# A change to a kernel

A Trainium2 kernel in Tile. Each change is traced through the code before it is run; then its result is given, and at the end why.

## The inputs

From the reference program:

~~~python
D_MODEL = 1024
BATCH = 1
SEQ = 1024
DEPTH = 1
MLSTM_HEADS = 4
MLSTM_HEAD_DIM = 256
MLSTM_WIDTH = MLSTM_HEADS * MLSTM_HEAD_DIM
MLSTM_CHUNK = 128
N_GATE_COLS = 4 * MLSTM_HEADS
LRU_WIDTH = D_MODEL
LRU_BLOCKS = 8
LRU_BLOCK_DIM = LRU_WIDTH // LRU_BLOCKS
LRU_C = 8.0
CONV_WIDTH = 4
CONV_PAD = (2, 1)
PEER_HEADS = 8
PEER_N_KEYS = 128
PEER_N_EXPERTS = PEER_N_KEYS * PEER_N_KEYS
PEER_QUERY_DIM = 256
PEER_HALF = PEER_QUERY_DIM // 2
PEER_TOPK = 16
PEER_TOKEN_BLOCK = 128
EPS = 1e-6
IN_SPLIT_SIZES = (MLSTM_WIDTH, MLSTM_WIDTH, N_GATE_COLS, LRU_WIDTH, LRU_WIDTH, 2 * D_MODEL)
D_IN = MLSTM_WIDTH * 2 + N_GATE_COLS + LRU_WIDTH * 2 + 2 * D_MODEL
kernel_name = "hybrid_mlstm_rglru_peer_encoder"
~~~

The reference program's inputs, by name, type and shape:

~~~text
x: float32 [1, 1024, 1024]
norm1_g: float32 [1, 1024]
w_in: float32 [1, 1024, 6160]
b_gates: float32 [1, 16]
mlstm_conv_w: float32 [1, 4, 1024]
mlstm_conv_b: float32 [1, 1024]
mlstm_w_q: float32 [1, 4, 256, 256]
mlstm_w_k: float32 [1, 4, 256, 256]
mlstm_w_v: float32 [1, 4, 256, 256]
mlstm_norm_g: float32 [1, 1024]
lru_conv_w: float32 [1, 4, 1024]
lru_conv_b: float32 [1, 1024]
lru_w_r: float32 [1, 2, 8, 128, 128]
lru_b_r: float32 [1, 2, 1024]
lru_w_i: float32 [1, 2, 8, 128, 128]
lru_b_i: float32 [1, 2, 1024]
lru_lambda: float32 [1, 2, 1024]
w_branch_mlstm: float32 [1, 1024, 1024]
w_branch_lru: float32 [1, 1024, 1024]
w_out: float32 [1, 1024, 1024]
norm2_g: float32 [1, 1024]
peer_w_q: float32 [1, 1024, 2048]
peer_sub_keys: float32 [1, 8, 2, 128, 128]
peer_u: float32 [1, 16384, 1024]
peer_v: float32 [1, 16384, 1024]
final_norm_g: float32 [1024]
~~~

## The kernel

This version passes the check below. Parts that the changes do not touch are left out, as marked.

~~~python
import itertools
from contextlib import ExitStack
import numpy as np
import concourse.bass as bass
import concourse.tile as tile
from concourse import mybir
F32 = mybir.dt.float32
F32R = mybir.dt.float32r
F16 = mybir.dt.float16
I32 = mybir.dt.int32
U32 = mybir.dt.uint32
AF = mybir.ActivationFunctionType
OP = mybir.AluOpType
AX = mybir.AxisListType
PSUM = bass.MemoryType.PSUM
DRAM = bass.MemoryType.DRAM
D = 1024
S = 1024
NB = 8
H = 4
HD = 256
NC = 8
EPS = 1e-6
NEG = -1.0e30
FMIN = -3.0e38
V_G1, V_MCW, V_MCB, V_MNG = 0, 8, 40, 48
V_LCW, V_LCB, V_BR, V_BI, V_LAM, V_G2, V_BG = 56, 88, 96, 112, 128, 144, 152
NV = 153
class K:
    def __init__(self, tc, A, out, dbg=None):
        self.tc, self.nc, self.A, self.out = tc, tc.nc, A, out
        self.dbg = dbg or {}
        self.uid = 0
    def name(self, p="t"):
        self.uid += 1
        return f"{p}{self.uid}"
    def u(self, dt=F32, w=None):
        t = self.pool.tile([128, w or self.pool_w], dt, name=self.name("u"), tag="u")
        return t
    def x(self, dt=F32):
        return self.pool.tile([128, 1024], dt, name=self.name("x"), tag="x", bufs=self.x_bufs)
    def ps(self):
        return self.pp.tile([128, 512], F32, name=self.name("ps"), tag="ps")
    def small(self, shape, dt=F32, tag="s", bufs=2):
        return self.sp.tile(list(shape), dt, name=self.name("s"), tag=tag, bufs=bufs)
    def const(self, shape, dt=F32):
        return self.cp.tile(list(shape), dt, name=self.name("c"))
    def mconst(self, shape, dt=F32):
        return self.sp.tile(list(shape), dt, name=self.name("c"), tag=self.name("mc"), bufs=1)
    def dram(self, shape, dt=F32):
        return self.dp.tile(list(shape), dt, name=self.name("d"))
    def sub(self, eng, out, a, b):
        (self.nc.vector if eng == "v" else self.nc.gpsimd).tensor_tensor(out, a, b, op=OP.subtract)
    def split(self, src, hi, lo, eng="v"):
        self.nc.scalar.activation(hi, src, AF.Copy)
        self.sub(eng, lo, src, hi.bitcast(F32))
    def mm3(self, out, w, m, first=True, last=True):
        (wh, wl), (mh, ml) = w, m
        mm = self.nc.tensor.matmul
        mm(out, wh, mh, start=first, stop=False)
        mm(out, wh, ml, start=False, stop=False)
        mm(out, wl, mh, start=False, stop=last)
    def ws_plan(self, items):
        self.ws_items = items
        self.ws_raw, self.ws_hl = {}, {}
        self.ws_nl = self.ws_ns = self.ws_i = 0
    def ws_load(self, upto):
        while self.ws_nl <= min(upto, len(self.ws_items) - 1):
            key, srcs, w, eng = self.ws_items[self.ws_nl]
            raw = self.wp.tile([128, 1024], F32, name=self.name("wr"), tag="raw", bufs=3)
            o = 0
            for s_ap, n in srcs:
                self.nc.sync.dma_start(raw[:, o:o + n], s_ap)
                o += n
            self.ws_raw[self.ws_nl] = raw
            self.ws_nl += 1
    def ws_split(self, upto):
        while self.ws_ns <= min(upto, len(self.ws_items) - 1):
            key, srcs, w, eng = self.ws_items[self.ws_ns]
            self.ws_load(self.ws_ns)
            raw = self.ws_raw.pop(self.ws_ns)
            hi = self.wp.tile([128, 1024], F32R, name=self.name("wh"), tag="hi", bufs=2)
            lo = self.wp.tile([128, 1024], F32R, name=self.name("wl"), tag="lo", bufs=2)
            self.split(raw[:, :w], hi[:, :w], lo[:, :w], eng)
            self.ws_hl[self.ws_ns] = (hi, lo)
            self.ws_ns += 1
    def ws_get(self, key):
        i = self.ws_i
        assert self.ws_items[i][0] == key, (self.ws_items[i][0], key)
        self.ws_i += 1
        self.ws_load(i + 2)
        self.ws_split(i + 1)
        return self.ws_hl.pop(i)
    def setup(self):
        nc = self.nc
        jp = self.mconst([128, 128], I32)
        nc.gpsimd.iota(jp, pattern=[[1, 128]], base=0, channel_multiplier=-1)
        self.ident = self.const([128, 128])
        nc.vector.tensor_scalar(self.ident, jp, 0.0, None, op0=OP.is_equal)
# ... lines 100 to 110 left out
        nc.sync.dma_start(self.pv, self.A["pvec"])
    def vec(self, base, i=0):
        return self.pv[:, base + i:base + i + 1]
    def stage_a(self):
        nc, A = self.nc, self.A
# ... lines 116 to 132 left out
        for h in range(2):
            p = self.ps()
            for i in range(4):
                dg = self.small([128, 128], tag="dgs", bufs=2)
                nc.vector.tensor_scalar(dg, self.ident, rs[:, h * 4 + i:h * 4 + i + 1], None, op0=OP.mult)
                nc.tensor.matmul(p[:, i * 128:i * 128 + 128], self.ones, dg, start=True, stop=True)
            rr.append(p)
        self.hh = [self.hp.tile([128, S], F32R, name=f"hh{d}") for d in range(NB)]
        self.hl = [self.hp.tile([128, S], F32R, name=f"hl{d}") for d in range(NB)]
# ... lines 142 to 147 left out
    def proj(self, blk):
        wh, wl = self.ws_get(("in", blk))
        p2 = [self.ps(), self.ps()]
        for h in range(2):
            c = slice(h * 512, h * 512 + 512)
            for db in range(NB):
                w = slice(db * 128, db * 128 + 128)
                self.mm3(p2[h], (wh[:, w], wl[:, w]), (self.hh[db][:, c], self.hl[db][:, c]), db == 0, db == NB - 1)
        return p2
    def lru_prep(self):
        nc = self.nc
        lam = self.pv[:, V_LAM:V_LAM + 16]
        self.sp8 = self.mconst([128, 2, 16])
        neg = self.small([128, 16], tag="q16", bufs=8)
        nc.vector.tensor_scalar(neg, lam, -1.0, None, op0=OP.mult)
        r = self.softplus(neg, [128, 16])
        nc.vector.tensor_scalar(self.sp8[:, 0], r, -8.0, None, op0=OP.mult)
        nc.vector.tensor_scalar(self.sp8[:, 1], r, 8.0, None, op0=OP.mult)
    def softplus(self, y, shape):
        nc = self.nc
        tg = "q" + str(shape[1])
        mk = lambda: self.small(shape, tag=tg, bufs=8)
        z, s, s2, p = mk(), mk(), mk(), mk()
        nc.scalar.activation(z, y, AF.Abs)
        nc.scalar.activation(z, z, AF.Exp, scale=-1.0)
        nc.vector.tensor_scalar(s, z, 2.0, None, op0=OP.add)
        nc.vector.reciprocal(s, s)
# ... lines 175 to 184 left out
    def conv(self, dst, src, wbase, bbase, blk):
        nc = self.nc
        nc.scalar.activation(dst[:, :S], src[:, 0:S], AF.Identity, scale=self.vec(wbase, blk), bias=self.vec(bbase, blk))
        for j in range(1, 4):
            nc.vector.scalar_tensor_tensor(dst[:, :S], src[:, j:j + S], self.vec(wbase, 8 * j + blk), dst[:, :S],
                                           op0=OP.mult, op1=OP.add)
    def pad_evac(self, p2):
        nc = self.nc
        x = self.u()
        nc.gpsimd.memset(x[:, 0:2], 0.0)
        nc.gpsimd.memset(x[:, S + 2:S + 3], 0.0)
        for h in range(2):
            nc.scalar.activation(x[:, 2 + h * 512:2 + h * 512 + 512], p2[h], AF.Copy)
        return x
    def lru1(self, n):
        nc = self.nc
        x = self.pad_evac(self.proj(16 + n))
        g2 = self.proj(24 + n)
        gl = self.u()
        for h in range(2):
            nc.scalar.activation(gl[:, h * 512:h * 512 + 512], g2[h], AF.Gelu)
        xc = self.u()
        self.conv(xc, x, V_LCW, V_LCB, n)
        xh, xl = self.u(F32R), self.u(F32R)
        self.split(xc[:, :S], xh[:, :S], xl[:, :S])
        self.lru_st = (gl, xc, xh, xl)
# ... lines 211 to 213 left out
        wh, wl = self.ws_get(("lru", n))
# ... lines 215 to 248 left out
    def spill(self, dst, blk, y):
        hi, lo = self.u(F32R), self.u(F32R)
        self.split(y[:, :S], hi[:, :S], lo[:, :S])
        self.nc.gpsimd.dma_start(dst[0, blk], hi[:, :S].bitcast(F32))
        self.nc.gpsimd.dma_start(dst[1, blk], lo[:, :S].bitcast(F32))
# ... lines 254 to 262 left out
        gp = p[:, :128].rearrange("p (c g) -> p c g", g=16)
# ... lines 264 to 269 left out
    def gates_b(self):
        nc = self.nc
        p = self.ps()
        for d in range(2):
            nc.tensor.matmul(p[:, d * 32:d * 32 + 32], self.tri[:, d], self.nlf[:, d * 32:d * 32 + 32], start=True, stop=True)
        self.bcum = self.mconst([128, 64])
        nc.vector.tensor_scalar(self.bcum, p[:, :64], -1.0, None, op0=OP.mult)
        self.bias = self.mconst([128, 64])
        nc.vector.tensor_tensor(self.bias, self.icol.rearrange("p d c h -> p (d c h)"), self.bcum, op=OP.subtract)
# ... lines 279 to 311 left out
    def gates_e(self):
# ... lines 313 to 317 left out
        R = self.small([64, 128], tag="R", bufs=1)
        nc.vector.tensor_scalar(R, self.cm, mc, -1.0, op0=OP.max, op1=OP.mult)
        W = self.small([64, 128], tag="W", bufs=1)
# ... lines 321 to 365 left out
        wh, wl = self.ws_get(("qk", h))
# ... lines 367 to 379 left out
        wh, wl = self.ws_get(("v", h))
# ... lines 381 to 394 left out
    def bc_rows(self, src, d, h):
        return bass.AP(tensor=src.tensor, offset=src.offset + (d * 32 + h) * 128, ap=[[0, 128], [4 * 128, NC], [1, 128]])
    def ml_core(self, h, st):
# ... lines 398 to 419 left out
        for g in range(2):
# ... lines 421 to 428 left out
            for c2 in range(2):
# ... lines 430 to 434 left out
                for i in range(2):
                    c = g * 4 + c2 * 2 + i
                    for d in range(2):
                        nc.scalar.activation(kw[d][g][:, (c % 4) * 256:(c % 4) * 256 + 256], p[:, i * 256:i * 256 + 256],
                                             AF.Copy, scale=col(self.wst, d, c))
        ht = [self.u(), self.u()]
        hv = lambda c: ht[c // 4][:, (c % 4) * 256:(c % 4) * 256 + 256]
        Cs = [None, None]
        seen = set()
        for i in range(NC):
            for d in range(2):
                c = i if d == 0 else NC - 1 - i
                t = slice(c * 128, c * 128 + 128)
                pn = self.ps()
                if i > 0:
                    for e in range(2):
                        nc.tensor.matmul(pn[:, 0:257], qs[d][e][:, t], Cs[d][:, e], start=e == 0, stop=False)
                nc.tensor.matmul(pn[:, 0:257], E[d][:, c], vv[c // 4][:, c % 4, 0:257], start=i == 0, stop=True)
                if i < NC - 1:
                    cn = self.small([128, 2, 257], tag=f"C{d}", bufs=2)
                    for e in range(2):
                        pc = self.ps()
                        nc.tensor.matmul(pc[:, 0:257], kw[d][c // 4][:, (c % 4) * 256 + e * 128:(c % 4) * 256 + e * 128 + 128],
                                         vv[c // 4][:, c % 4, 0:257], start=True, stop=True)
                        if i == 0:
                            nc.vector.tensor_copy(cn[:, e], pc[:, 0:257])
                        else:
                            nc.vector.scalar_tensor_tensor(cn[:, e], Cs[d][:, e], col(self.decay, d, c), pc[:, 0:257],
                                                           op0=OP.mult, op1=OP.add)
# ... lines 464 to 468 left out
                if c not in seen:
                    seen.add(c)
                    nc.scalar.activation(hv(c), pn[:, 0:256], AF.Copy, scale=r)
                else:
                    nc.vector.scalar_tensor_tensor(hv(c), pn[:, 0:256], r, hv(c), op0=OP.mult, op1=OP.add)
        return ht
    def ml_o(self, h):
        nc = self.nc
        so = []
        for e in range(2):
            p2 = self.proj(8 + 2 * h + e)
            t = self.u()
            for hf in range(2):
                nc.scalar.activation(t[:, hf * 512:hf * 512 + 512], p2[hf], AF.Sigmoid)
            so.append(t)
        return so
    def ml_out(self, h, ht, so):
# ... lines 486 to 497 left out
        for e in range(2):
# ... lines 499 to 505 left out
            self.spill(self.ym_d, 2 * h + e, y)
    def mg(self, blk):
        nc = self.nc
        p2 = self.proj(32 + blk)
        t = self.u()
        for hf in range(2):
            nc.scalar.activation(t[:, hf * 512:hf * 512 + 512], p2[hf], AF.Sigmoid)
        nc.gpsimd.dma_start(self.mg_d[blk], t[:, :S])
    def mixers(self):
        plan = []
        inw = lambda b: plan.append((("in", b), [(self.A["win"][b], 1024)], 1024, "v"))
        seq = []
        for n in range(NB + 1):
            if n < NB:
                seq += [("lru1", n)]
            if n == 0:
                seq += [("ga",)]
            if n > 0:
                seq += [("lru2", n - 1)]
            if 1 <= n <= 5:
                seq += [("g" + "bcdef"[n - 1],)]
            if n == NB - 1:
                seq += [("x", 0)]
        seq += [("mg", 0), ("mg", 1)]
        for h in range(H):
            seq += [("qkv", h)]
            seq += [("x", h + 1)] if h < H - 1 else [("mg", 14), ("mg", 15)]
            seq += [("core", h), ("o", h), ("mg", 2 + 3 * h), ("out", h), ("mg", 3 + 3 * h), ("mg", 4 + 3 * h)]
        for s_ in seq:
            if s_[0] == "lru1":
                inw(16 + s_[1])
                inw(24 + s_[1])
            elif s_[0] == "lru2":
                n = s_[1]
                plan.append((("lru", n), [(self.A["lwr"][n], 256), (self.A["lwi"][n], 256)], 512, "v"))
            elif s_[0] == "ga":
                inw(48)
            elif s_[0] == "x":
                inw(2 * s_[1])
                inw(2 * s_[1] + 1)
            elif s_[0] == "o":
                inw(8 + 2 * s_[1])
                inw(9 + 2 * s_[1])
            elif s_[0] == "mg":
                inw(32 + s_[1])
            elif s_[0] == "qkv":
# ... lines 552 to 556 left out
        st = {}
        for s_ in seq:
            o = s_[0]
            if o == "lru1":
                self.lru1(s_[1])
                st["l", s_[1]] = self.lru_st
            elif o == "lru2":
                self.lru2(s_[1], st.pop(("l", s_[1])))
            elif o[0] == "g" and len(o) == 2:
                getattr(self, "gates_" + o[1])()
            elif o == "x":
                st["x", s_[1]] = self.ml_x(s_[1])
            elif o == "qkv":
                self.ml_qkv(s_[1], st["x", s_[1]])
            elif o == "core":
                st["h", s_[1]] = self.ml_core(s_[1], st.pop(("x", s_[1])))
            elif o == "o":
                st["o", s_[1]] = self.ml_o(s_[1])
            elif o == "out":
                self.ml_out(s_[1], st.pop(("h", s_[1])), st.pop(("o", s_[1])))
            elif o == "mg":
                self.mg(s_[1])
    def merge_items(self, g):
        A = self.A
        e = lambda i: "v" if i % 3 else "p"
        it = []
        for nm, n in (("bm", 8), ("bl", 8), ("wo", 8), ("wq", 16)):
            it += [((nm, g, i), [(A[nm][i], 1024)], 1024, e(i)) for i in range(n)]
        return it
    def load_hl(self, src, t0, T):
        r = []
        for i in range(4):
            pr = []
            for hl in range(2):
                t = self.u(F32R)
                self.nc.sync.dma_start(t[:, :2 * T].bitcast(F32).rearrange("p (c t) -> p c t", t=T),
                                       src[hl, 2 * i:2 * i + 2, :, t0:t0 + T].rearrange("c p t -> p c t"))
                pr.append(t)
            r.append(pr)
        return lambda cb, hl: r[cb // 2][hl][:, (cb % 2) * T:(cb % 2) * T + T]
    def merge(self, g, b0, nb):
        nc = self.nc
        T, t0 = nb * 128, b0 * 128
        pair = lambda lst, d: lst[d // 2][:, (d % 2) * T:(d % 2) * T + T]
        y = self.load_hl(self.ym_d, t0, T)
        mt = []
        for d in range(NB):
# ... lines 604 to 606 left out
            nc.sync.dma_start(gt[:, :T], self.mg_d[d, :, t0:t0 + T])
            wh, wl = self.ws_get(("bm", g, d))
            p = self.ps()[:, :T]
            for cb in range(NB):
                w = slice(cb * 128, cb * 128 + 128)
                self.mm3(p, (wh[:, w], wl[:, w]), (y(cb, 0), y(cb, 1)), cb == 0, cb == NB - 1)
            nc.vector.tensor_tensor(pair(mt, d), p, gt[:, :T], op=OP.mult)
            yield
        y = self.load_hl(self.yl_d, t0, T)
        mh, ml = [], []
        for d in range(NB):
# ... lines 618 to 621 left out
            nc.sync.dma_start(gt[:, :T], self.mg_d[8 + d, :, t0:t0 + T])
            wh, wl = self.ws_get(("bl", g, d))
            p = self.ps()[:, :T]
            for cb in range(NB):
                w = slice(cb * 128, cb * 128 + 128)
                self.mm3(p, (wh[:, w], wl[:, w]), (y(cb, 0), y(cb, 1)), cb == 0, cb == NB - 1)
            nc.vector.tensor_tensor(gt[:, :T], p, gt[:, :T], op=OP.mult)
            nc.vector.tensor_tensor(pair(mt, d), pair(mt, d), gt[:, :T], op=OP.add)
            self.split(pair(mt, d), pair(mh, d), pair(ml, d))
            yield
        x1, pss, pend = [], self.ps()[:, :T], None
        for d in range(NB):
# ... lines 634 to 636 left out
            nc.sync.dma_start(xt[:, :T], self.A["xT"][d, :, t0:t0 + T])
            wh, wl = self.ws_get(("wo", g, d))
            p = self.ps()[:, :T]
            for cb in range(NB):
                w = slice(cb * 128, cb * 128 + 128)
                self.mm3(p, (wh[:, w], wl[:, w]), (pair(mh, cb), pair(ml, cb)), cb == 0, cb == NB - 1)
            if pend is not None:
                nc.tensor.matmul(pss, self.ones, pend, start=d == 1, stop=False)
            nc.vector.tensor_tensor(pair(x1, d), p, xt[:, :T], op=OP.add)
            nc.scalar.activation(xt[:, :T], pair(x1, d), AF.Square)
            pend = xt[:, :T]
            yield
        for b in range(nb):
            xn = self.u()
            for hf in range(2):
                p = self.ps()
                for i in range(4):
                    nc.tensor.transpose(p[:, i * 128:i * 128 + 128], pair(x1, hf * 4 + i)[:, b * 128:b * 128 + 128], self.ident)
                nc.scalar.activation(xn[:, hf * 512:hf * 512 + 512], p, AF.Copy)
            nc.sync.dma_start(self.x1_d[b0 + b], xn[:, :D])
        nc.tensor.matmul(pss, self.ones, pend, start=False, stop=True)
        rr = self.u()[:, :T]
        nc.vector.tensor_scalar(rr, pss, 1.0 / D, EPS, op0=OP.mult, op1=OP.add)
# ... lines 660 to 662 left out
        for d in range(4):
            hh.append(self.u(F32R))
            hl.append(self.u(F32R))
        qh = lambda d: (pair(hh, d), pair(hl, d))
        for d in range(NB):
            t = pair(x1, d)
            nc.vector.scalar_tensor_tensor(t, t, self.vec(V_G2, d), rr, op0=OP.mult, op1=OP.mult)
            self.split(t, *qh(d))
            if d % 2 and b0 < self.ND:
                n = min(nb, self.ND - b0) * 128
                for i, hx in enumerate((hh, hl)):
                    nc.sync.dma_start(self.h2t_d[i, d - 1:d + 1, :, t0:t0 + n].rearrange("c p t -> p c t"),
                                      hx[d // 2][:, :2 * T].bitcast(F32).rearrange("p (c t) -> p c t", t=T)[:, :, :n])
        yield
        qt = []
        for c in range(16):
            if c % 2 == 0:
                qt.append(self.u())
            wh, wl = self.ws_get(("wq", g, c))
            p = self.ps()[:, :T]
            for d in range(NB):
                w = slice(d * 128, d * 128 + 128)
                self.mm3(p, (wh[:, w], wl[:, w]), qh(d), d == 0, d == NB - 1)
            nc.scalar.activation(pair(qt, c), p, AF.Copy)
            if c == 3:
                for b in range(max(0, self.ND - b0), nb):
                    hn = self.u()
                    for hf in range(2):
                        p = self.ps()
                        for i in range(4):
                            nc.tensor.transpose(p[:, i * 128:i * 128 + 128], pair(x1, hf * 4 + i)[:, b * 128:b * 128 + 128], self.ident)
                        nc.scalar.activation(hn[:, hf * 512:hf * 512 + 512], p, AF.Copy)
                    nc.sync.dma_start(self.h2_d[b0 + b], hn[:, :D])
            if c % 4 == 3:
                qd = c // 4
                key = self.u()
                nc.sync.dma_start(key[:, :512], self.A["keys"][qd])
                for b in range(nb):
                    p = self.ps()
                    for i in range(4):
                        nc.tensor.matmul(p[:, i * 128:i * 128 + 128], pair(qt, qd * 4 + i)[:, b * 128:b * 128 + 128],
                                         key[:, i * 128:i * 128 + 128], start=True, stop=True)
                    sc = self.u()
                    nc.scalar.activation(sc[:, :512], p, AF.Copy)
                    nc.sync.dma_start(self.sc_d[b0 + b, :, qd], sc[:, :512])
            yield
    STAIR = [(0, 1, 16, 0), (1, 1, 8, 16), (2, 1, 5, 24), (3, 1, 4, 29), (4, 1, 3, 33), (5, 3, 2, 36), (8, 8, 1, 42)]
    NCAND = 50
    def stair(self, eng, out, src):
        for a, na, nb, o in self.STAIR:
            x = src[:, :, 0, a:a + na]
            y = src[:, :, 1, 0:nb]
            z = out[:, :, o:o + na * nb]
            if na > 1 and nb > 1:
                x = x[:, :, :, None].to_broadcast([128, 8, na, nb])
                y = y[:, :, None, :].to_broadcast([128, 8, na, nb])
                z = z.rearrange("p h (a b) -> p h a b", b=nb)
            elif na == 1:
                x = x.to_broadcast([128, 8, nb])
            else:
                y = y.to_broadcast([128, 8, na])
            eng.tensor_tensor(z, x, y, op=OP.add)
    def top16(self, vals, v, ix, n):
        nc = self.nc
        r = self.small([128, 128], tag="rep", bufs=3)[:, :n]
        nc.vector.max(v[:, 0:8], vals)
        nc.vector.match_replace(r, v[:, 0:8], vals, FMIN)
        nc.vector.max(v[:, 8:16], r)
        nc.vector.max_index(ix[:, 0:8], v[:, 0:8], vals)
        nc.vector.max_index(ix[:, 8:16], v[:, 8:16], r)
    def topk(self, b, res):
        nc = self.nc
        sc = []
        for i in range(2):
            t = self.x()
            nc.sync.dma_start(t.rearrange("p (q n) -> p q n", n=512), self.sc_d[b, :, 2 * i:2 * i + 2])
            sc.append(t)
        v = self.small([128, 8, 2, 16], tag="tv", bufs=1)
        ix = self.small([128, 8, 2, 16], U32, tag="ti", bufs=1)
        for hp in range(16):
            self.top16(sc[hp // 8][:, (hp % 8) * 128:(hp % 8) * 128 + 128], v[:, hp // 2, hp % 2], ix[:, hp // 2, hp % 2], 128)
            yield
        ixf = self.small([128, 8, 2, 16], tag="tif", bufs=1)
        nc.vector.tensor_copy(ixf, ix)
        nc.vector.tensor_scalar(ixf[:, :, 0], ixf[:, :, 0], 128.0, None, op0=OP.mult)
        cand = self.small([128, 8, self.NCAND], tag="cand", bufs=1)
        ci = self.small([128, 8, self.NCAND], tag="ci", bufs=1)
        self.stair(nc.vector, cand, v)
        self.stair(nc.gpsimd, ci, ixf)
        yield
        bv = self.small([128, 8, 16], tag="bv", bufs=1)
        bp = self.small([128, 8, 16], U32, tag="bp", bufs=1)
        for h in range(8):
            self.top16(cand[:, h], bv[:, h], bp[:, h], self.NCAND)
            if h % 2:
                yield
        ph = self.small([128, 8, 16], F16, tag="ph", bufs=1)
        nc.vector.tensor_copy(ph, bp)
        gate = self.small([128, 8, 16], tag="gate", bufs=2)
        nc.vector.tensor_tensor(gate, bv, bv[:, :, 0:1].to_broadcast([128, 8, 16]), op=OP.subtract)
        nc.scalar.activation(gate, gate, AF.Exp)
        ssum = self.small([128, 8], tag="ssum", bufs=2)
        nc.vector.tensor_reduce(ssum, gate, axis=AX.X, op=OP.add)
        nc.vector.reciprocal(ssum, ssum)
        nc.vector.tensor_tensor(gate, gate, ssum[:, :, None].to_broadcast([128, 8, 16]), op=OP.mult)
        yield
        idf = self.small([128, 8, 16], tag="idf", bufs=2)
        n = self.NCAND
        pr = [None] * 8
        for h in range(9):
            if h < 8:
                oh = self.small([128, n, 16], F16, tag="oh", bufs=2)
                nc.vector.tensor_tensor(oh, self.iota_p, ph[:, h:h + 1].to_broadcast([128, n, 16]), op=OP.is_equal)
                pr[h] = self.x()[:, :n * 16].rearrange("p (a k) -> p a k", k=16)
                nc.gpsimd.tensor_tensor(pr[h], oh, ci[:, h][:, :, None].to_broadcast([128, n, 16]), op=OP.mult)
            if h > 0:
                nc.vector.tensor_reduce(idf[:, h - 1], pr[h - 1].rearrange("p a k -> p k a"), axis=AX.X, op=OP.add)
                pr[h - 1] = None
            if h % 2:
                yield
        res["id"], res["gate"] = idf.rearrange("p h k -> p (h k)"), gate.rearrange("p h k -> p (h k)")
    def gsmall(self, shape, dt=F32, tag="s", bufs=2):
        return self.gp.tile(list(shape), dt, name=self.name("g"), tag=tag, bufs=bufs)
    def gmat(self, b, res):
        nc = self.nc
        idi = self.gsmall([128, 128], I32, tag="idi", bufs=1)
        nc.vector.tensor_copy(idi, res["id"])
        ij = self.gsmall([128, 2, 128], I32, tag="ij", bufs=1)
        nc.vector.tensor_single_scalar(ij[:, 0], idi, 7, op=OP.logical_shift_right)
        nc.vector.tensor_single_scalar(ij[:, 1], idi, 127, op=OP.bitwise_and)
        ijf = self.gsmall([128, 2, 128], tag="ijf", bufs=1)
        nc.vector.tensor_copy(ijf, ij)
        yield
        p = self.ps()
        nc.tensor.transpose(p[:, 0:128], ijf[:, 0], self.ident)
        nc.tensor.transpose(p[:, 128:256], ijf[:, 1], self.ident)
        nc.tensor.transpose(p[:, 256:384], res["gate"], self.ident)
        ijh = self.gsmall([128, 2, 128], F16, tag="ijh", bufs=2)
        nc.vector.tensor_copy(ijh, p[:, 0:256].rearrange("p (a t) -> p a t", t=128))
        gh = self.gsmall([128, 2, 128], F16, tag="gh", bufs=2)
        nc.scalar.activation(gh[:, 0], p[:, 256:384], AF.Copy, scale=32768.0)
        nc.vector.scalar_tensor_tensor(gh[:, 1], p[:, 256:384], 32768.0, gh[:, 0], op0=OP.mult, op1=OP.subtract)
        yield
        TS, TG = 4, self.TG
        bc = lambda x, t: x[:, None, t:t + TS].to_broadcast([128, 128, TS])
        prev = None
        for s_ in range(128 // TS + 1):
            if s_ < 128 // TS:
                t = s_ * TS
                oi, oj, ghi, glo = (self.gsmall([128, 128, TS], F16, tag="oh%d" % i, bufs=2) for i in range(4))
                nc.vector.tensor_tensor(oi, self.iota_n, bc(ijh[:, 0], t), op=OP.is_equal)
                nc.vector.tensor_tensor(oj, self.iota_n, bc(ijh[:, 1], t), op=OP.is_equal)
                nc.vector.tensor_tensor(ghi, oj, bc(gh[:, 0], t), op=OP.mult)
                (nc.gpsimd if s_ % 2 else nc.vector).tensor_tensor(glo, oj, bc(gh[:, 1], t), op=OP.mult)
                cur = (t, oi, ghi, glo)
            else:
                cur = None
            if prev is not None:
                t, oi, ghi, glo = prev
                if t % TG == 0:
                    stg = self.gp.tile([128, 32, TG, 4], F32, name=self.name("stg"), tag="stg", bufs=2)
                for q in range(TS // 4):
                    p = self.ps()
                    for k in range(4):
                        i = q * 4 + k
                        o = p[:, k * 128:k * 128 + 128]
                        nc.tensor.matmul(o, oi[:, :, i], ghi[:, :, i], start=True, stop=False)
                        nc.tensor.matmul(o, oi[:, :, i], glo[:, :, i], start=False, stop=True)
                    tt = t % TG + q * 4
                    nc.scalar.activation(stg[:, :, tt:tt + 4, :].rearrange("p g t j -> p t g j"),
                                         p.rearrange("p (t g j) -> p t g j", t=4, j=4), AF.Copy, scale=1.0 / 32768.0)
                if (t + TS) % TG == 0:
                    tb = b * 128 + t + TS - TG
                    nc.sync.dma_start(self.g_d[:, :, tb:tb + TG, :].rearrange("g i t j -> i g t j"), stg)
            prev = cur
            yield
    def side_dense(self, blocks):
        for b in blocks:
            res = {}
            yield from self.topk(b, res)
            yield from self.gmat(b, res)
    def dload(self, nm, j):
        if j > 127:
            return
        t = self.wp.tile([128, 1024], F32, name=self.name("wr"), tag="raw", bufs=3)
        self.nc.sync.dma_start(t, self.A[nm][j])
        if nm == "u5" and j % 4 == 0:
            self.gt[j // 4] = self.gp.tile([128, self.TD, 4], F32, name=self.name("gt"), tag="gt", bufs=2)
            self.nc.sync.dma_start(self.gt[j // 4], self.g_d[j // 4])
        self.dw[nm, j] = t
    def dsplit(self, nm, j):
        if j > 127:
            return
        t = self.dw[nm, j]
        if nm == "u5":
            h = self.wp.tile([128, 1024], F32R, name=self.name("wh"), tag="hi", bufs=2)
            l = self.wp.tile([128, 1024], F32R, name=self.name("wl"), tag="lo", bufs=2)
        else:
            h = self.d2.tile([128, 1024], F32R, name=self.name("vh"), tag="vh", bufs=2)
            l = self.d2.tile([128, 1024], F32R, name=self.name("vl"), tag="vl", bufs=2)
        self.split(t, h, l, "p" if nm == "u5" else "v")
        self.dw[nm, j] = (h, l)
    def dense(self):
        nc = self.nc
        TD, ND, N = self.TD, self.ND, self.TD // 2
        self.dw, self.gt = {}, {}
        outs = [(t, hf) for t in range(ND) for hf in range(2)]
        perm = {o: self.ps() for o in outs[:self.NPERM]}
        Y = [self.u() if any((t, hf) not in perm for hf in range(2)) else None for t in range(ND)]
        wt = {}
        def vout(o, j, w, v):
            t, hf = o
            c = slice(hf * 512, hf * 512 + 512)
            tt = slice(t * 128, t * 128 + 128)
            pm = o in perm
            p = perm[o] if pm else self.ps()
            self.mm3(p, (w[0][:, tt], w[1][:, tt]), (v[0][:, c], v[1][:, c]), not pm or j == 0, not pm or j == 127)
            if not pm:
                y = Y[t][:, c]
                if j == 0:
                    nc.vector.tensor_copy(y, p)
                else:
                    nc.vector.tensor_tensor(y, p, y, op=OP.add)
        self.dload("u5", 0)
        self.dsplit("u5", 0)
        vo = outs[self.NPERM:] + outs[:self.NPERM]
        for j in range(129):
            if j < 128:
                self.dload("u5", j + 1)
                self.dload("v5", j)
                self.dsplit("u5", j + 1)
                uh, ul = self.dw.pop(("u5", j))
                gel = self.d2.tile([128, TD], F32, name=self.name("gel"), tag="gel", bufs=2)
                wh = self.d2.tile([128, TD], F32R, name=self.name("wdh"), tag="wh", bufs=2)
                wl = self.d2.tile([128, TD], F32R, name=self.name("wdl"), tag="wl", bufs=2)
                for hf in range(2):
                    c = slice(hf * N, hf * N + N)
                    p = self.ps()[:, :N]
                    for db in range(NB):
                        w = slice(db * 128, db * 128 + 128)
                        self.mm3(p, (uh[:, w], ul[:, w]), (self.h2h[db][:, c], self.h2l[db][:, c]), db == 0, db == NB - 1)
                    nc.scalar.activation(gel[:, c], p, AF.Gelu)
                    nc.gpsimd.tensor_tensor(gel[:, c], gel[:, c], self.gt[j // 4][:, c, j % 4], op=OP.mult)
                    yield
            if j > 0:
                w, v = wt.pop(j - 1), self.dw.pop(("v5", j - 1))
            for n_, o in enumerate(vo):
                if j > 0:
                    vout(o, j - 1, w, v)
                if j < 128 and n_ == 4:
                    self.split(gel, wh, wl, "v")
                    wt[j] = (wh, wl)
                if j < 128 and n_ == len(vo) - 2:
                    self.dsplit("v5", j)
                yield
        self.perm, self.Y = perm, Y
    def finish(self, b, x):
        nc = self.nc
        ss = self.small([128, 1], tag="fss", bufs=2)
        j = self.u()
        nc.scalar.activation(j[:, :D], x, AF.Square, accum_out=ss)
        nc.vector.tensor_scalar(ss, ss, 1.0 / D, EPS, op0=OP.mult, op1=OP.add)
        nc.vector.reciprocal(ss, ss)
        nc.scalar.activation(ss, ss, AF.Sqrt)
        nc.vector.scalar_tensor_tensor(x, x, ss, self.fg[:, :D], op0=OP.mult, op1=OP.mult)
        nc.sync.dma_start(self.out[b * 128:b * 128 + 128, :], x)
    def dense_out(self):
        nc = self.nc
        for t in range(self.ND):
            x = self.u()
            nc.sync.dma_start(x[:, :D], self.x1_d[t])
            for hf in range(2):
                c = slice(hf * 512, hf * 512 + 512)
                y = self.perm.get((t, hf))
                if y is None:
                    y = self.Y[t][:, c]
                nc.vector.tensor_tensor(x[:, c], y, x[:, c], op=OP.add)
            self.finish(t, x[:, :D])
    def gather(self, blocks):
        nc = self.nc
        KB = 8
        for b in blocks:
            res = {}
            yield from self.topk(b, res)
            idi = self.small([128, 128], I32, tag="idg", bufs=2)
            nc.vector.tensor_copy(idi, res["id"])
# ... lines 949 to 952 left out
            nc.sync.dma_start(acc[:, :D], self.x1_d[b])
            junk = self.small([128, D], F16, tag="gjunk", bufs=1)
            rows = {}
            def fetch(k, which):
                t = self.x()
                nc.gpsimd.indirect_dma_start(out=t[:, :D], out_offset=None, in_=self.A["pu" if which == "u" else "pv"],
                                             in_offset=bass.IndirectOffsetOnAxis(ap=idi[:, k:k + 1], axis=0))
                rows[which, k] = t
# ... lines 961 to 967 left out
            LA = self.LA
# ... lines 969 to 971 left out
            for n, (which, k) in enumerate(order):
                if n + LA < len(order):
                    fetch(order[n + LA][1], order[n + LA][0])
                c = k // KB
                r = rows.pop((which, k))
                if which == "u":
# ... lines 978 to 981 left out
                    if k % KB == KB - 1:
                        w = self.small([128, KB], tag="wgt", bufs=2)
                        nc.scalar.activation(w, dots[c], AF.Gelu)
                        nc.vector.tensor_tensor(w, w, gate[:, c * KB:c * KB + KB], op=OP.mult)
                        ws[c] = w
                else:
                    nc.vector.scalar_tensor_tensor(acc[:, :D], r[:, :D], ws[c][:, k % KB:k % KB + 1], acc[:, :D],
                                                   op0=OP.mult, op1=OP.add)
                yield
            self.finish(b, acc[:, :D])
            yield
    def late_consts(self):
        nc = self.nc
        A = self.A
        n = self.NCAND
        self.iota_p = self.cp2.tile([128, n, 16], F16, name="iota_p")
        nc.gpsimd.iota(self.iota_p, pattern=[[1, n], [0, 16]], base=0, channel_multiplier=0, allow_small_or_imprecise_dtypes=True)
        self.iota_n = self.gp.tile([128, 128, 4], F16, name="iota_n")
        nc.gpsimd.iota(self.iota_n, pattern=[[1, 128], [0, 4]], base=0, channel_multiplier=0, allow_small_or_imprecise_dtypes=True)
def body(tc, A, out, dbg=None, ND=6):
    nc = tc.nc
    kk = K(tc, A, out, dbg)
    kk.ND, kk.TD, kk.TG, kk.NPERM, kk.LA = ND, ND * 128, 16, 4, 4
    with ExitStack() as es:
        mk = lambda **a: es.enter_context(tc.tile_pool(**a))
        al = lambda **a: tc.alloc_tile_pool(reuse_waits="tile", **a)
        kk.cp = mk(name="cp", bufs=1)
        kk.wp = mk(name="wp", bufs=2)
        kk.pp = mk(name="pp", bufs=8, space=PSUM)
        kk.dp = mk(name="dp", bufs=1, space=DRAM)
        kk.hp = al(name="hp", bufs=1)
        kk.sp = al(name="sp1", bufs=2, side="right")
        kk.pool = al(name="m1", bufs=22, side="right")
        kk.pool_w = 1032
        kk.yl_d, kk.ym_d = kk.dram([2, NB, 128, S]), kk.dram([2, NB, 128, S])
        kk.mg_d = kk.dram([16, 128, S])
        kk.x1_d, kk.h2_d = kk.dram([8, 128, D]), kk.dram([8, 128, D])
        kk.sc_d = kk.dram([8, 128, 4, 512])
        kk.g_d = kk.dram([32, 128, kk.TD, 4])
        kk.h2t_d = kk.dram([2, NB, 128, kk.TD])
        kk.setup()
        kk.stage_a()
        kk.lru_prep()
        kk.mixers()
        kk.pool.release()
        kk.sp.release()
        kk.hp.release()
        kk.cp2 = al(name="cp2", bufs=1)
        kk.sp = al(name="sp2", bufs=2, side="right")
        kk.gp = al(name="gp2", bufs=2, side="right")
        kk.late_consts()
        kk.pool = al(name="m2", bufs=M2_BUFS, side="right")
        kk.pool_w, kk.x_bufs = 1024, 5
        groups = GROUPS
        kk.ws_plan([it for g in range(len(groups)) for it in kk.merge_items(g)])
        kk.ws_load(1)
        main = itertools.chain(*(kk.merge(g, b0, nb) for g, (b0, nb) in enumerate(groups[1:], 1)))
        for _ in kk.merge(0, *groups[0]):
            pass
        side = kk.side_dense(range(ND))
        for _ in main:
            for _ in range(SIDE):
                next(side, None)
        for _ in side:
            pass
        kk.pool.release()
        kk.gp.release()
        kk.cp3 = al(name="cp3", bufs=1)
        kk.h2h, kk.h2l = ([kk.cp3.tile([128, kk.TD], F32R, name=f"h2{x}{d}") for d in range(NB)] for x in "hl")
        for i, hx in enumerate((kk.h2h, kk.h2l)):
            for d in range(NB):
                nc.sync.dma_start(hx[d].bitcast(F32), kk.h2t_d[i, d])
        kk.gp = al(name="gp3", bufs=2, side="right")
        kk.d2 = al(name="d2", bufs=2, side="right")
        kk.pool = al(name="m3", bufs=M3_BUFS, side="right")
        kk.x_bufs = 5
        kk.fg = kk.u()
        nc.sync.dma_start(kk.fg[:, :D], bass.AP(tensor=A["fg"].tensor, offset=A["fg"].offset, ap=[[0, 128], [1, D]]))
        for _ in kk.dense():
            pass
        for _ in kk.gather(range(ND, 8)):
            pass
        kk.dense_out()
        kk.pool.release()
        kk.d2.release()
        kk.gp.release()
        kk.sp.release()
        kk.cp3.release()
        kk.cp2.release()
M2_BUFS = 25
M3_BUFS = 8
GROUPS = [(0, 4), (4, 4)]
SIDE = 5
def host(**i):
    f = lambda a: np.ascontiguousarray(a)
    a = {k: np.asarray(v) for k, v in i.items()}
    x = a["x"][0]
    d = {}
    d["xT"] = f(x.T.reshape(8, 128, S))
    w = a["w_in"][0]
    blk = lambda m: f(m.reshape(m.shape[0] // 128, 128, m.shape[1] // 128, 128).transpose(2, 1, 0, 3).reshape(
        m.shape[1] // 128, 128, m.shape[0]))
    d["win"] = blk(np.concatenate([w[:, :2048], w[:, 2064:], w[:, 2048:2064], np.zeros((D, 112), np.float32)], axis=1))
    hw = lambda m: f(m[0].reshape(H, 2, 128, 256).transpose(0, 2, 1, 3).reshape(H, 128, 512))
    d["mwq"], d["mwk"], d["mwv"] = hw(a["mlstm_w_q"]), hw(a["mlstm_w_k"]), hw(a["mlstm_w_v"])
    lw = lambda m: f(m[0].transpose(1, 2, 0, 3).reshape(8, 128, 256))
    d["lwr"], d["lwi"] = lw(a["lru_w_r"]), lw(a["lru_w_i"])
    col = lambda v: v.reshape(-1, 128).T
    d["pvec"] = f(np.concatenate([
        col(a["norm1_g"][0]), col(a["mlstm_conv_w"][0]), col(a["mlstm_conv_b"][0]), col(a["mlstm_norm_g"][0]),
        col(a["lru_conv_w"][0]), col(a["lru_conv_b"][0]), col(a["lru_b_r"][0]), col(a["lru_b_i"][0]),
        col(a["lru_lambda"][0]), col(a["norm2_g"][0]),
        np.concatenate([a["b_gates"][0], np.zeros(112, np.float32)])[:, None]], axis=1))
    d["bm"], d["bl"], d["wo"], d["wq"] = (blk(a[n][0]) for n in ("w_branch_mlstm", "w_branch_lru", "w_out", "peer_w_q"))
    d["keys"] = f(a["peer_sub_keys"][0].reshape(4, 4, 128, 128).transpose(0, 3, 1, 2).reshape(4, 128, 512))
    d["pu"], d["pv"] = f(a["peer_u"][0]), f(a["peer_v"][0])
    d["u5"] = f(a["peer_u"][0].reshape(128, 128, 8, 128).transpose(1, 3, 2, 0).reshape(128, 128, 1024))
    d["v5"] = f(a["peer_v"][0].reshape(128, 128, 1024).transpose(1, 0, 2))
    d["fg"] = f(a["final_norm_g"])
    return d
def kernel(**inputs):
    import concourse.bacc as bacc
    from concourse.bass_utils import run_bass_kernel_spmd
    arrays = {"in_" + k: v for k, v in host(**inputs).items()}
    nc = bacc.Bacc("TRN2", target_bir_lowering=False, num_devices=1)
    A = {k[3:]: nc.dram_tensor(k, v.shape, mybir.dt.from_np(v.dtype), kind="ExternalInput").ap() for k, v in arrays.items()}
    out = nc.dram_tensor("out_y", (S, D), F32, kind="ExternalOutput").ap()
    with tile.TileContext(nc) as tc:
        body(tc, A, out)
    r = run_bass_kernel_spmd(nc, [arrays], core_ids=[0])
    return r.results[0]["out_y"].reshape(1, S, D)
~~~

## The check

Each version is built for the chip and then run in the instruction-level simulator with its race detector on. The run must end, and the outputs must be finite and agree with the reference within bounds. A version can fail by a data race, a semaphore race, a deadlock, NaN or inf, wrong values, a read of memory that it has not written, or a refusal by the build. The simulator fills memory that was never written with NaN and refuses most reads of bytes that still belong to an earlier tile. Tile gives a tile its slot at its first write; tiles of one tag take their slots in the order in which the code first writes them, while other ready work may be reordered; a deadlock over slots is found when the kernel is built. The race detector takes semaphore waits and drains, with what follows from them, as order. Queue order serves between TensorE's matmuls and transposes, except in the row-tile case below; on another engine it does not order a compute instruction's write after an earlier compute instruction's read, whatever the distance. It also counts as data races, when nothing orders them, two engines on one PSUM bank and 32-partition quadrant, reads included; two matmuls from different row tiles of one tiling mode into one bank and quadrant; and two Pool instructions in which different Q7 cores both read or both write the same 16 partitions, the cores being counted from each operand's start partition. A wait on an engine's compute instruction covers its earlier compute instructions. Most reads of SBUF or PSUM bytes last written under another tensor's name are refused, padding included.

## Change 1, to the kernel above

~~~diff
--- before.py
+++ after.py
@@ -79,8 +79,8 @@
             key, srcs, w, eng = self.ws_items[self.ws_ns]
             self.ws_load(self.ws_ns)
             raw = self.ws_raw.pop(self.ws_ns)
-            hi = self.wp.tile([128, 1024], F32R, name=self.name("wh"), tag="hi", bufs=2)
-            lo = self.wp.tile([128, 1024], F32R, name=self.name("wl"), tag="lo", bufs=2)
+            hi = self.wp.tile([128, 1024], F32R, name=self.name("wh"), tag="hi", bufs=self.wb)
+            lo = self.wp.tile([128, 1024], F32R, name=self.name("wl"), tag="lo", bufs=self.wb)
             self.split(raw[:, :w], hi[:, :w], lo[:, :w], eng)
             self.ws_hl[self.ws_ns] = (hi, lo)
             self.ws_ns += 1
@@ -526,11 +526,14 @@
                 seq += [("g" + "bcdef"[n - 1],)]
             if n == NB - 1:
                 seq += [("x", 0)]
-        seq += [("mg", 0), ("mg", 1)]
+        mg = iter(range(16))
+        m = lambda n: [("mg", next(mg)) for _ in range(n)]
+        seq += m(MG[0])
         for h in range(H):
             seq += [("qkv", h)]
-            seq += [("x", h + 1)] if h < H - 1 else [("mg", 14), ("mg", 15)]
-            seq += [("core", h), ("o", h), ("mg", 2 + 3 * h), ("out", h), ("mg", 3 + 3 * h), ("mg", 4 + 3 * h)]
+            seq += [("x", h + 1)] if h < H - 1 else m(MG[1])
+            seq += [("core", h), ("o", h)] + m(MG[2]) + [("out", h)] + m(MG[3])
+        seq += [("mg", i) for i in mg]
         for s_ in seq:
             if s_[0] == "lru1":
                 inw(16 + s_[1])
@@ -578,7 +581,7 @@
                 self.mg(s_[1])
     def merge_items(self, g):
         A = self.A
-        e = lambda i: "v" if i % 3 else "p"
+        e = lambda i: "v" if g == 0 else "p"
         it = []
         for nm, n in (("bm", 8), ("bl", 8), ("wo", 8), ("wq", 16)):
             it += [((nm, g, i), [(A[nm][i], 1024)], 1024, e(i)) for i in range(n)]
@@ -802,8 +805,10 @@
         gh = self.gsmall([128, 2, 128], F16, tag="gh", bufs=2)
         nc.scalar.activation(gh[:, 0], p[:, 256:384], AF.Copy, scale=32768.0)
         nc.vector.scalar_tensor_tensor(gh[:, 1], p[:, 256:384], 32768.0, gh[:, 0], op0=OP.mult, op1=OP.subtract)
+        gf = self.gsmall([128, 2, 128], tag="gf", bufs=2)
+        nc.vector.tensor_copy(gf, gh)
         yield
-        TS, TG = 4, self.TG
+        TS, TG = 8, self.TG
         bc = lambda x, t: x[:, None, t:t + TS].to_broadcast([128, 128, TS])
         prev = None
         for s_ in range(128 // TS + 1):
@@ -812,8 +817,16 @@
                 oi, oj, ghi, glo = (self.gsmall([128, 128, TS], F16, tag="oh%d" % i, bufs=2) for i in range(4))
                 nc.vector.tensor_tensor(oi, self.iota_n, bc(ijh[:, 0], t), op=OP.is_equal)
                 nc.vector.tensor_tensor(oj, self.iota_n, bc(ijh[:, 1], t), op=OP.is_equal)
-                nc.vector.tensor_tensor(ghi, oj, bc(gh[:, 0], t), op=OP.mult)
-                (nc.gpsimd if s_ % 2 else nc.vector).tensor_tensor(glo, oj, bc(gh[:, 1], t), op=OP.mult)
+                if s_ % 2:
+                    nc.vector.tensor_tensor(ghi, oj, bc(gh[:, 0], t), op=OP.mult)
+                else:
+                    for i in range(TS):
+                        nc.scalar.activation(ghi[:, :, i], oj[:, :, i], AF.Copy, scale=gf[:, 0, t + i:t + i + 1])
+                if s_ % 4 < 3:
+                    nc.gpsimd.tensor_tensor(glo, oj, bc(gh[:, 1], t), op=OP.mult)
+                else:
+                    for i in range(TS):
+                        nc.scalar.activation(glo[:, :, i], oj[:, :, i], AF.Copy, scale=gf[:, 1, t + i:t + i + 1])
                 cur = (t, oi, ghi, glo)
             else:
                 cur = None
@@ -855,8 +868,8 @@
             return
         t = self.dw[nm, j]
         if nm == "u5":
-            h = self.wp.tile([128, 1024], F32R, name=self.name("wh"), tag="hi", bufs=2)
-            l = self.wp.tile([128, 1024], F32R, name=self.name("wl"), tag="lo", bufs=2)
+            h = self.wp.tile([128, 1024], F32R, name=self.name("wh"), tag="hi", bufs=self.wb)
+            l = self.wp.tile([128, 1024], F32R, name=self.name("wl"), tag="lo", bufs=self.wb)
         else:
             h = self.d2.tile([128, 1024], F32R, name=self.name("vh"), tag="vh", bufs=2)
             l = self.d2.tile([128, 1024], F32R, name=self.name("vl"), tag="vl", bufs=2)
@@ -885,7 +898,9 @@
                     nc.vector.tensor_tensor(y, p, y, op=OP.add)
         self.dload("u5", 0)
         self.dsplit("u5", 0)
-        vo = outs[self.NPERM:] + outs[:self.NPERM]
+        np_, pm_ = outs[self.NPERM:], outs[:self.NPERM]
+        r = len(np_) // len(pm_)
+        vo = [o for i in range(len(pm_)) for o in np_[i * r:i * r + r] + pm_[i:i + 1]]
         for j in range(129):
             if j < 128:
                 self.dload("u5", j + 1)
@@ -994,24 +1009,25 @@
         nc = self.nc
         A = self.A
         n = self.NCAND
-        self.iota_p = self.cp2.tile([128, n, 16], F16, name="iota_p")
+        self.iota_p = self.cp.tile([128, n, 16], F16, name="iota_p")
         nc.gpsimd.iota(self.iota_p, pattern=[[1, n], [0, 16]], base=0, channel_multiplier=0, allow_small_or_imprecise_dtypes=True)
-        self.iota_n = self.gp.tile([128, 128, 4], F16, name="iota_n")
-        nc.gpsimd.iota(self.iota_n, pattern=[[1, 128], [0, 4]], base=0, channel_multiplier=0, allow_small_or_imprecise_dtypes=True)
+        self.iota_n = self.gp.tile([128, 128, 8], F16, name="iota_n")
+        nc.gpsimd.iota(self.iota_n, pattern=[[1, 128], [0, 8]], base=0, channel_multiplier=0, allow_small_or_imprecise_dtypes=True)
 def body(tc, A, out, dbg=None, ND=6):
     nc = tc.nc
     kk = K(tc, A, out, dbg)
     kk.ND, kk.TD, kk.TG, kk.NPERM, kk.LA = ND, ND * 128, 16, 4, 4
+    kk.wb = WB
     with ExitStack() as es:
         mk = lambda **a: es.enter_context(tc.tile_pool(**a))
         al = lambda **a: tc.alloc_tile_pool(reuse_waits="tile", **a)
         kk.cp = mk(name="cp", bufs=1)
-        kk.wp = mk(name="wp", bufs=2)
+        kk.wp = al(name="wp", bufs=2)
         kk.pp = mk(name="pp", bufs=8, space=PSUM)
         kk.dp = mk(name="dp", bufs=1, space=DRAM)
         kk.hp = al(name="hp", bufs=1)
         kk.sp = al(name="sp1", bufs=2, side="right")
-        kk.pool = al(name="m1", bufs=22, side="right")
+        kk.pool = al(name="m1", bufs=M1_BUFS, side="right")
         kk.pool_w = 1032
         kk.yl_d, kk.ym_d = kk.dram([2, NB, 128, S]), kk.dram([2, NB, 128, S])
         kk.mg_d = kk.dram([16, 128, S])
@@ -1026,7 +1042,6 @@
         kk.pool.release()
         kk.sp.release()
         kk.hp.release()
-        kk.cp2 = al(name="cp2", bufs=1)
         kk.sp = al(name="sp2", bufs=2, side="right")
         kk.gp = al(name="gp2", bufs=2, side="right")
         kk.late_consts()
@@ -1046,6 +1061,9 @@
             pass
         kk.pool.release()
         kk.gp.release()
+        kk.wp.release()
+        kk.wp = al(name="wp2", bufs=2)
+        kk.wb = 2
         kk.cp3 = al(name="cp3", bufs=1)
         kk.h2h, kk.h2l = ([kk.cp3.tile([128, kk.TD], F32R, name=f"h2{x}{d}") for d in range(NB)] for x in "hl")
         for i, hx in enumerate((kk.h2h, kk.h2l)):
@@ -1067,11 +1085,14 @@
         kk.gp.release()
         kk.sp.release()
         kk.cp3.release()
-        kk.cp2.release()
-M2_BUFS = 25
+        kk.wp.release()
+M2_BUFS = 22
 M3_BUFS = 8
 GROUPS = [(0, 4), (4, 4)]
 SIDE = 5
+MG = (2, 2, 2, 0)
+M1_BUFS = 20
+WB = 3
 def host(**i):
     f = lambda a: np.ascontiguousarray(a)
     a = {k: np.asarray(v) for k, v in i.items()}
~~~

### Trace

1. The diff, in order.
   - `ws_split`: tags `hi`, `lo` go from 2 to `self.wb` slots.
   - `mixers`: the gate blocks `mg` are drawn from an iterator, by `MG`.
   - `merge_items`: the low part is on VectorE for group 0, on Pool for group 1.
   - `gmat`: new tile `gf`; TS 4 to 8; `ghi` and `glo` shared among VectorE, ScalarE and Pool.
   - `dsplit`: `self.wb`.
   - `dense`: order of `vo`.
   - `late_consts`: `iota_p` moves to `cp`; `iota_n` widens to 8.
   - `body`: `wp` becomes releasable, then `wp2`; `cp2` goes; `m1` 22 to 20, `m2` 25 to 22.

2. `mixers`. Is every block made once, and does the plan match the calls? `m(MG[0])` gives 0 and 1. For h = 0, 1, 2 there are two each (2..7). For h = 3, `m(MG[1])` gives 8, 9 and `m(MG[2])` gives 10, 11. `m(0)` is an empty list. `seq += [("mg", i) for i in mg]` drains 12..15. All sixteen appear once. The plan and the calls both walk this one finished `seq`, so the assert in `ws_get` compares equal keys. The local `mg` does not hide `self.mg`. Every `mg_d` block is written before `merge` reads it.

3. Weight ring with wb = 3. At `ws_get` i, `ws_load(i + 2)` and `ws_split(i + 1)` run. At most pairs i and i+1 are in use, with pair i-1 draining. Raw keeps 3 slots: i+1 is read by the split and i+2 is loading. The extra slot only loosens things. `kk.wb = WB` is set before `mixers`.

4. Pool split for group 1: `self.sub("p", lo, src, hi.bitcast(F32))`. All operands are SBUF and start at partition 0, so GpSimd is allowed them. `hi` comes from ScalarE, which is a tracked cross-engine dependency. Each Q7 core keeps its own 16 partitions, so neighbouring Pool instructions do not mix partitions.

5. `gmat` scale operand. Is `gf[:, 0, t + i:t + i + 1]` the right number? After the transpose, `gh[:, 0]` is [slot, token] and `oj[p, n, i]` is the one-hot for slot p, token t+i. The VectorE form multiplies by `gh[p, 0, t+i]`; the ScalarE form scales partition p by `gf[p, 0, t+i]`, an exact fp32 copy of that fp16 value. The one-hot holds 0 or 1, so the product is exact in F16. `gf` is written by `tensor_copy(gf, gh)` after both halves of `gh`. The Trainium skill's ScalarE page allows a [128,1] pointer scale, in `func(scale * in + bias)`. The values agree.

6. `gmat` coverage. Even s_: `ghi` on ScalarE with i = 0..7, the whole free extent; odd s_: VectorE. `s_ % 4` in 0, 1, 2: `glo` on Pool; 3: ScalarE, eight columns. No column is left unwritten.
   Trips: s_ = 0 writes t = 0; s_ = 1 writes t = 8 and consumes t = 0, where `t % TG == 0` makes `stg`; q = 0, 1 give tt = 0, 4. s_ = 2 consumes t = 8: tt = 8, 12, and (8+8) % 16 == 0 stores with tb = b*128 + 0. The last trip s_ = 16 has cur None and consumes t = 120: tb = b*128 + 112, ending at 128. `i` reaches 7, inside TS. `iota_n` is [128,128,8], matching the broadcast.

7. Slots of `oh0..oh3`: 2 each. At s_ the new set is written while the set of s_-1 waits for its matmuls; set s_-2 was consumed in the previous trip's code. Two suffice. Matmul pairs use start then stop on their own 128 columns, closed before the next group in that bank begins, so the clearing of written bits harms no open sum.

8. `dense` order. `outs` has 12 entries, NPERM 4: `np_` 8, `pm_` 4, r = 2. `vo` has 4*3 = 12, each once. At j = 0, n_ = 4 splits `gel`, n_ = 10 splits `v5`. At j = 1, `wt.pop(0)` and `dw.pop(("v5", 0))` find them. At j = 128 only vout 127 runs. Permanent sums take four banks at their first write, each with `start` at j = 0 and `stop` at 127; temporary ones rotate in the other four. No shared bank, and `vh` slot j is apart from slot j-1.

9. Pool stacking. Left side: `cp`, `wp`, `hp`. `hp` goes first, leaving `wp` on top. `cp2` no longer lies above it, so `kk.wp.release()` follows stack order. By then `side` is exhausted and every merge item popped. `wp2` then `cp3` go on the left, and end as `cp3`, `wp`. `late_consts` writes `iota_p` before `topk`; `cp` lives to the end. A late tag in an open pool also occurs in `sp2`, which gains `idg` after `m3` opens.

10. Space in the merge phase, bytes per partition. `wp` 36864; `m2` 22*4096 + 5*4096 = 110592; `gp2`: idi 512, ij 1024, ijf 1024, ijh 1024, gh 1024, gf 2048, oh 4*2*2048 = 16384, stg 16384, iota_n 2048, together 41472. Sum 188928, plus `cp` and `sp2`.
    The dense phase is unchanged: `wp2` 28672, `cp3` 49152, `gp3` 24576, `d2` 34816, `m3` 53248, sum 190464, plus the same `cp` and `sp2`. That set fitted before, with `iota_p` in `cp2`. The merge phase is 1536 smaller, so it fits too.

11. Space in the mixers. `m1` gives back 2*4128 = 8256; `hi`, `lo` take 8192 and `iota_p` 1600, so growth is 1536. The printed part is 65536 + 36864 + 82560 = 184960; `cp` and `sp1` are partly left out, so the total cannot be formed.

12. Slots of `m2` with 22. Peak in `merge` for T = 512, at the second branch's last trip: y 8, mt 1 (the others had their last access in earlier trips), mh 4, ml 4, gt 1 = 18. In `wo`: mh, ml 8, x1 4, xt 2 = 14. In `wq`: hh, hl 8, qt 2, key 1, sc 1 or 2 = 12 or 13; at `c == 3` in group 1: hh, hl 8, qt 2, x1 4, hn 1 = 15. Side work uses tag `x` and other pools. 18 is within 22, with four spare.

13. Slots of `m1` with 20. Printed part in `ml_core`: qs 4, kw 4, E 2, vv 2, ht 2 = 14, taking each as a `u` tile, plus what `ml_x(h + 1)` keeps. That function and the allocations of `ml_qkv` are left out, so a count over 20 can be neither shown nor excluded. The reordering puts two `mg` tiles before `out`, when only ht 2 and so 2 are visibly held for head h.

14. Weighing. No printed line gives a race, wrong value or unwritten read. The riskiest new access is the ScalarE read of `gf` by column, closed by `nc.vector.tensor_copy(gf, gh)` before it and its matching [slot, token] layout. The remaining hazards are slot starvation in `m1` and 1536 more bytes in the mixers, neither visible. The forecast is a pass.

Verdict before the run: it passes the check (chance of passing: 77 in 100).

### Result

The version produced NaN or inf.

~~~text
NonfiniteError: d6_80 has 65536 nan elements, 50%
~~~

## Trying a fix

The DRAM tile `d6` is `sc_d`, sixth `dram` call. A `topk` load takes 128*2*512 = 131072 elements; 65536 NaN is one missing `qd`. `TS = 8` cuts `gmat` from 35 yields to 19; with 26 in `topk`, a block falls from 61 to 45. Four blocks take 180 steps, where 244 exceeded the 41*5 = 205 that group 1's `merge` grants. Step 181 starts block 4 after main yield 37, c = 11: `sc_d[4]` holds qd 0 to 2, and qd 3 comes only at c = 15. The code reads before it writes, so no dependency helps. A repair must keep blocks 4 and 5 behind group 1. Splitting the generator at `groups[0][1]` does so for any step count; lowering `SIDE` would hold only by count.

~~~diff
--- before.py
+++ after.py
@@ -1054,9 +1054,9 @@
         for _ in kk.merge(0, *groups[0]):
             pass
-        side = kk.side_dense(range(ND))
+        side = kk.side_dense(range(groups[0][1]))
         for _ in main:
             for _ in range(SIDE):
                 next(side, None)
-        for _ in side:
+        for _ in itertools.chain(side, kk.side_dense(range(groups[0][1], ND))):
             pass
         kk.pool.release()
~~~

Blocks 0 to 3 read scores that group 0 wrote, and blocks 4 and 5 start only after `main` ends, so every `sc_d` read follows its write. Their 180 steps keep the same interleaving; later calls return None. No tile or pool grows, and the failed version had already passed the build. The remaining risk is a fault in the later dense or gather phase, perhaps not reached by the first run. Chance of passing: 89 in 100.

The patched version passed the check.

The run confirms that holding blocks 4 and 5 behind `main` removes the NaN and that the later phases pass; the patched version was not run on a chip. The order is cured whatever `SIDE` is. Calls 181 to 205 now do nothing, but the scores are complete only at main yield 41, so no usable overlap is lost. `range(groups[0][1])` assumes `ND` of at least 4; `min(ND, groups[0][1])` would mend that.

## Why change 1 failed

The rule comes from the code: the order in which generators are advanced is the order of the trace, and a read traced before its write has no write to depend on. `next(side, None)` tests no progress of `merge`. Before the change, only the length of four blocks kept block 4 behind group 1. A chip would be harmed: it would rank whatever the DRAM held.

The trace in hindsight. No step counted the calls of the side generator against those of `main`. Step 6 found the shorter loop ("The last trip s_ = 16") but used it only for indices. Step 9, "By then `side` is exhausted", is true at the release but does not say how far `side` runs while group 1 is still in `merge`. Step 12 set the side work apart as using other pools, and missed that `topk` reads the `sc_d` which `merge` writes. Step 14's "No printed line gives a race, wrong value or unwritten read" is false, and its list of remaining hazards omits this order. The lines that the count uses are printed: `for _ in range(SIDE)`, the `yield` lines of `topk`, `gmat` and `merge`, and `GROUPS = [(0, 4), (4, 4)]`. The count takes the few left-out lines of `merge` to hold no further `yield`; the reported half of NaN agrees with it.

The sums of step 11 hold on recount, but step 10 has a slip unrelated to this failure. `iota_n` is allocated without `bufs` in `gp2`, whose default is `bufs=2`, so it reserves 4096 bytes and not 2048. `gp2` is then 43520 and the merge sum 190976, which is 512 more than the dense sum and not 1536 less. The inference "so it fits too" was therefore not proved by the count; the patched version, with the same tile sizes and slot counts, shows that it fits.

To carry over. When a change alters the number of yields in either of two generators interleaved by a fixed ratio, or alters the ratio or the order of their work, recount both and find the point at which the consumer first reads what the producer writes. Here halving a loop's trips removed the only margin.
